# Residual/norm chain split into finer stages, layer-1 mixer fill reordered, and context turns interleaved with the first FFN up-projections

A Trainium2 kernel in Tile, reviewed for correctness before it was run.

## The reference

~~~python
import math
import jax, jax.numpy as jnp
from jax import lax
import numpy as np
D_MODEL = 1024
BATCH = 1
SEQ = 256
DEPTH = 2
GRID_W = 64
CTX_LEN = 256
MIX = 256
N_BRANCH = 4
RET_HEADS = 4
RET_HEAD_DIM = MIX // RET_HEADS
CHUNK = 128
POOL_WINDOWS = (2, 4, 8, 16)
POOL_GROUP = MIX // len(POOL_WINDOWS)
FFT_GROUPS = 4
FFT_GROUP_DIM = MIX // FFT_GROUPS
D_FF = -(-8 * D_MODEL // (3 * 256)) * 256
IN_WIDTH = 9 * MIX + N_BRANCH * D_MODEL
ROPE_BASE = 10000.0
EPS = 1e-6
kernel_name = 'hybrid_retention_conv_fourier_pool_dit_block'
def rmsnorm(x, g):
    xf = x.astype(jnp.float32)
    y = xf * lax.rsqrt(jnp.mean(xf * xf, axis=-1, keepdims=True) + EPS)
    return (y * g.astype(jnp.float32)).astype(x.dtype)
def rope_1d(x, pos):
    half = x.shape[-1] // 2
    freqs = ROPE_BASE ** (-jnp.arange(half, dtype=jnp.float32) / half)
    ang = pos[:, None] * freqs[None, :]
    cos, sin = jnp.cos(ang), jnp.sin(ang)
    x1, x2 = x[..., :half], x[..., half:]
    return jnp.concatenate([x1 * cos - x2 * sin, x1 * sin + x2 * cos], axis=-1)
def rope_2d(x, rows, cols):
    half = x.shape[-1] // 2
    return jnp.concatenate([rope_1d(x[..., :half], rows), rope_1d(x[..., half:], cols)], axis=-1)
def heads(t):
    b, n, _ = t.shape
    return t.reshape(b, n, RET_HEADS, RET_HEAD_DIM).transpose(0, 2, 1, 3).astype(jnp.float32)
def retention_direction(q, k, v, log_g, s0, strict):
    b, h, n, dk = q.shape
    dv = v.shape[-1]
    nc = n // CHUNK
    idx = jnp.arange(CHUNK, dtype=jnp.float32)
    diff = idx[:, None] - idx[None, :]
    mask = (diff > 0) if strict else (diff >= 0)
    intra = jnp.where(mask[None], jnp.exp(log_g[:, None, None] * jnp.maximum(diff, 0.0)[None]), 0.0)
    q_decay = jnp.exp(log_g[:, None] * (idx + 1.0)[None])[None, :, :, None]
    k_decay = jnp.exp(log_g[:, None] * (CHUNK - 1.0 - idx)[None])[None, :, :, None]
    chunk_decay = jnp.exp(log_g * CHUNK)[None, :, None, None]
    def to_chunks(t):
        return jnp.moveaxis(t.reshape(b, h, nc, CHUNK, t.shape[-1]), 2, 0)
    def step(state, inp):
        qc, kc, vc = inp
        scores = jnp.einsum('bhid,bhjd->bhij', qc, kc) * intra[None]
        out = (jnp.einsum('bhij,bhjv->bhiv', scores, vc)
               + jnp.einsum('bhid,bhdv->bhiv', qc, state) * q_decay)
        state = state * chunk_decay + jnp.einsum('bhjd,bhjv->bhdv', kc * k_decay, vc)
        return state, out
    state, ys = lax.scan(step, s0, (to_chunks(q), to_chunks(k), to_chunks(v)))
    return jnp.moveaxis(ys, 0, 2).reshape(b, h, n, dv), state
def bidirectional_retention(q, k, v, log_g, s_fwd0, s_bwd0):
    y_f, s_f = retention_direction(q, k, v, log_g[0], s_fwd0, False)
    flip = lambda t: t[:, :, ::-1]
    y_b, s_b = retention_direction(flip(q), flip(k), flip(v), log_g[1], s_bwd0, True)
    return y_f + flip(y_b), s_f, s_b
def retention_output(y, g):
    mu = jnp.mean(y, axis=-1, keepdims=True)
    var = jnp.mean(jnp.square(y - mu), axis=-1, keepdims=True)
    y = (y - mu) * lax.rsqrt(var + EPS)
    b, h, n, d = y.shape
    y = y.transpose(0, 2, 1, 3).reshape(b, n, h * d)
    return (y * jax.nn.silu(g.astype(jnp.float32))).astype(g.dtype)
def short_conv(p, conv_w):
    bg, cg, xv = p[..., 4 * MIX:5 * MIX], p[..., 5 * MIX:6 * MIX], p[..., 6 * MIX:7 * MIX]
    u = jnp.pad(cg * xv, ((0, 0), (1, 1), (0, 0)))
    conv = u[:, :-2] * conv_w[0] + u[:, 1:-1] * conv_w[1] + u[:, 2:] * conv_w[2]
    return bg * conv
def fourier_mix(u):
    b, n, _ = u.shape
    z = jnp.fft.fft2(u.astype(jnp.float32).reshape(b, n, FFT_GROUPS, FFT_GROUP_DIM), axes=(1, 3), norm='ortho')
    return jnp.real(z).reshape(b, n, MIX).astype(u.dtype)
def multiscale_pool(u, pool_w, pool_scale):
    b, n, _ = u.shape
    uf = u.astype(jnp.float32)
    csum = jnp.concatenate([jnp.zeros((b, 1, MIX), jnp.float32), jnp.cumsum(uf, axis=1)], axis=1)
    t = jnp.arange(n)
    outs = []
    for gi, w in enumerate(POOL_WINDOWS):
        lo = jnp.clip(t - w // 2, 0, n)
        hi = jnp.clip(t - w // 2 + w, 0, n)
        sl = slice(gi * POOL_GROUP, (gi + 1) * POOL_GROUP)
        cs = csum[:, :, sl]
        mean = (cs[:, hi] - cs[:, lo]) / (hi - lo).astype(jnp.float32)[None, :, None]
        outs.append(mean - uf[:, :, sl])
    pooled = jnp.stack(outs, axis=2)
    mixed = jnp.einsum('bngi,gio->bngo', pooled, pool_w.astype(jnp.float32)).reshape(b, n, MIX)
    return (mixed * pool_scale.astype(jnp.float32)).astype(u.dtype)
def mixer_output(p, ret_y, conv_w, pool_w, pool_scale, w_branch, w_o):
    branches = (retention_output(ret_y, p[..., 3 * MIX:4 * MIX]),
                short_conv(p, conv_w),
                fourier_mix(p[..., 7 * MIX:8 * MIX]),
                multiscale_pool(p[..., 8 * MIX:9 * MIX], pool_w, pool_scale))
    gates = jax.nn.sigmoid(p[..., 9 * MIX:])
    merged = 0.0
    for i, br in enumerate(branches):
        merged = merged + gates[..., i * D_MODEL:(i + 1) * D_MODEL] * (br @ w_branch[i])
    return merged @ w_o
def swiglu(h, w_up, w_down):
    a, u = jnp.split(h @ w_up, 2, axis=-1)
    return (jax.nn.silu(a) * u) @ w_down
def setup_inputs(seed: int = 0) -> dict:
    key = jax.random.key(seed)
    ks = jax.random.split(key, 16)
    nrm = lambda k, shape, s: jax.random.normal(k, shape, jnp.float32) * s
    base_decay = jnp.asarray(np.log(2.0 ** (5 + np.arange(RET_HEADS)) - 1.0).astype(np.float32))
    return {
        'x': nrm(ks[0], (BATCH, SEQ, D_MODEL), 1.0),
        'c': nrm(ks[1], (BATCH, D_MODEL), 1.0),
        'ctx': nrm(ks[2], (BATCH, CTX_LEN, D_MODEL), 1.0),
        'c_ctx': nrm(ks[3], (D_MODEL,), 1.0),
        'w_mod': nrm(ks[4], (DEPTH, D_MODEL, 6 * D_MODEL), 0.5 * D_MODEL ** -0.5),
        'b_mod': nrm(ks[5], (DEPTH, 6 * D_MODEL), 0.02),
        'norm_g': 1.0 + nrm(ks[6], (DEPTH, 4, D_MODEL), 0.02),
        'w_in': nrm(ks[7], (DEPTH, D_MODEL, IN_WIDTH), D_MODEL ** -0.5),
        'ret_decay': base_decay[None, None, :] + nrm(ks[8], (DEPTH, 2, RET_HEADS), 0.1),
        'conv_w': nrm(ks[9], (DEPTH, 3, MIX), 3 ** -0.5),
        'pool_w': nrm(ks[10], (DEPTH, len(POOL_WINDOWS), POOL_GROUP, POOL_GROUP), POOL_GROUP ** -0.5),
        'pool_scale': 1.0 + nrm(ks[11], (DEPTH, MIX), 0.02),
        'w_branch': nrm(ks[12], (DEPTH, N_BRANCH, MIX, D_MODEL), MIX ** -0.5),
        'w_o': nrm(ks[13], (DEPTH, D_MODEL, D_MODEL), D_MODEL ** -0.5),
        'ffn_w_up': nrm(ks[14], (DEPTH, D_MODEL, 2 * D_FF), D_MODEL ** -0.5),
        'ffn_w_down': nrm(ks[15], (DEPTH, D_FF, D_MODEL), D_FF ** -0.5),
    }
def reference(x, c, ctx, c_ctx, w_mod, b_mod, norm_g, w_in, ret_decay, conv_w, pool_w,
              pool_scale, w_branch, w_o, ffn_w_up, ffn_w_down):
    n = x.shape[1]
    ROWS = n // GRID_W
    rows = jnp.repeat(jnp.arange(ROWS, dtype=jnp.float32), GRID_W)
    cols = jnp.tile(jnp.arange(GRID_W, dtype=jnp.float32), ROWS)
    silu_c = jax.nn.silu(c)
    silu_cc = jax.nn.silu(c_ctx)
    scale_q = RET_HEAD_DIM ** -0.5
    for l in range(DEPTH):
        need_ctx = l < DEPTH - 1
        mod_l = (silu_c @ w_mod[l] + b_mod[l])[:, None, :]
        mod_c = (silu_cc @ w_mod[l] + b_mod[l])[None, None, :]
        sh1, sc1, g1, sh2, sc2, g2 = jnp.split(mod_l, 6, axis=-1)
        csh1, csc1, cg1, csh2, csc2, cg2 = jnp.split(mod_c, 6, axis=-1)
        h_lat = rmsnorm(x, norm_g[l, 0]) * (1.0 + sc1) + sh1
        h_ctx = rmsnorm(ctx, norm_g[l, 0]) * (1.0 + csc1) + csh1
        p_lat = h_lat @ w_in[l]
        p_ctx = h_ctx @ w_in[l]
        log_g = jax.nn.log_sigmoid(ret_decay[l].astype(jnp.float32))
        q_l = rope_2d(heads(p_lat[..., 0:MIX]) * scale_q, rows, cols)
        k_l = rope_2d(heads(p_lat[..., MIX:2 * MIX]), rows, cols)
        v_l = heads(p_lat[..., 2 * MIX:3 * MIX])
        q_c = heads(p_ctx[..., 0:MIX]) * scale_q
        k_c = heads(p_ctx[..., MIX:2 * MIX])
        v_c = heads(p_ctx[..., 2 * MIX:3 * MIX])
        s0 = jnp.zeros((x.shape[0], RET_HEADS, RET_HEAD_DIM, RET_HEAD_DIM), jnp.float32)
        y_c, s_f, s_b = bidirectional_retention(q_c, k_c, v_c, log_g, s0, s0)
        y_l, _, _ = bidirectional_retention(q_l, k_l, v_l, log_g, s_f, s_b)
        mix_lat = mixer_output(p_lat, y_l, conv_w[l], pool_w[l], pool_scale[l], w_branch[l], w_o[l])
        x = x + g1 * rmsnorm(mix_lat, norm_g[l, 1])
        h = rmsnorm(x, norm_g[l, 2]) * (1.0 + sc2) + sh2
        x = x + g2 * rmsnorm(swiglu(h, ffn_w_up[l], ffn_w_down[l]), norm_g[l, 3])
        if need_ctx:
            mix_ctx = mixer_output(p_ctx, y_c, conv_w[l], pool_w[l], pool_scale[l], w_branch[l], w_o[l])
            ctx = ctx + cg1 * rmsnorm(mix_ctx, norm_g[l, 1])
            hc = rmsnorm(ctx, norm_g[l, 2]) * (1.0 + csc2) + csh2
            ctx = ctx + cg2 * rmsnorm(swiglu(hc, ffn_w_up[l], ffn_w_down[l]), norm_g[l, 3])
    return x
_drawn_inputs = setup_inputs
def setup_inputs(seed=0):
    import zlib
    import numpy as np
    out = dict(_drawn_inputs(seed))
    spreads = {}
    factors = {}
    for name, (base, spread) in spreads.items():
        noise = np.random.default_rng([zlib.crc32(name.encode()), seed]).standard_normal(out[name].shape)
        drawn = base * np.exp(spread * noise) if base else spread * noise
        out[name] = __import__('jax').numpy.asarray(drawn.astype(out[name].dtype))
    for name, factor in factors.items():
        out[name] = (out[name] * factor).astype(out[name].dtype)
    return out
~~~

## The kernel before

This version passed the check below.

Parts that the change does not touch are left out, as marked.

~~~python
from contextlib import ExitStack
from functools import partial
import concourse.bass as bass
import concourse.tile as tile
from concourse import mybir
from concourse._compat import with_exitstack
F32 = mybir.dt.float32
F32R = mybir.dt.float32r
BF16 = mybir.dt.bfloat16
AF = mybir.ActivationFunctionType
ALU = mybir.AluOpType
AX = mybir.AxisListType
PSUM = bass.MemoryType.PSUM
DRAM = bass.MemoryType.DRAM
P = 128
D = 1024
KC = D // P
SEQ = 256
MIX = 256
HEADS = 4
DH = 64
NBR = 4
DFF = 2816
NF = DFF // P
DEPTH = 2
EPS = 1e-6
LOG2E = 1.4426950408889634
VROW = 528
PIECE = 33
NK = SEQ // 2 + 1
Q, K, V, G, BG, CG, XV, FU, PU, GATE = 0, 2, 4, 6, 8, 10, 12, 14, 16, 18
KEEP = 4
KEEPS = (4, 4, 4, 4)
AH = (3, 2, 2)
WARM = (2, 0.5, 0, 1)
WARM1 = 40
SOON = 12
# ... lines 38 to 43 left out
class Step:
    def __init__(self, blocks, fn, free=None, tick=True, ahead=2, lag=False):
        self.blocks, self.fn, self.tick, self.ahead, self.lag = blocks, fn, tick, ahead, lag
        self.free = blocks if free is None else free
class Weights:
    RAW, RING = 2, 4
# ... lines 50 to 68 left out
    def _load(self, b):
# ... lines 70 to 74 left out
        b.raw = self.rawp.tile([P, n], F32, tag=b.tag, name=f"raw_{b.name}")[:, : b.n]
# ... lines 76 to 78 left out
    def _split(self, b):
        if b.nth >= self.RING and not self.cutting[b.nth - self.RING].done:
            return False
        b.hi = self.ring.tile([P, 1280], F32R, tag="hi", name=f"hi_{b.name}")[:, : b.n]
        b.lo = self.ring.tile([P, 1280], F32R, tag="lo", name=f"lo_{b.name}")[:, : b.n]
# ... lines 84 to 138 left out
def kernel_body(ctx: ExitStack, tc: tile.TileContext, a: dict, out: bass.AP):
    ctx.enter_context(tc.manual_schedule())
    nc = tc.nc
    def pool(name, bufs=1, stack=ctx, **kw):
        return stack.enter_context(tc.tile_pool(name=name, bufs=bufs, reuse_waits="tile", **kw))
# ... lines 144 to 152 left out
    def bank(tag, name, shape=None, keep=False):
# ... lines 154 to 156 left out
        t = psum.tile([P, 512], F32, tag=f"bank{i}", name=name)
# ... lines 158 to 170 left out
    def load(pl, shape, src, name, eng=None, **kw):
        t = pl.tile(shape, F32, name=name, **kw)
        (eng or nc.sync).dma_start(t, src)
        return t
    def split(hi, lo, src):
        nc.scalar.activation(hi, src, AF.Copy)
        nc.vector.tensor_tensor(lo, src, hi.bitcast(F32), op=ALU.subtract)
    def mm3s(todo, last):
        for n, (i, j) in enumerate(((0, 0), (0, 1), (1, 0))):
            for m, (ps, st, mv) in enumerate(todo):
                nc.tensor.matmul(ps, lhsT=st[i], rhs=mv[j], start=False, stop=last and n == 2 and m == len(todo) - 1)
    def mm3(ps, st, mv, first, last):
        nc.tensor.matmul(ps, lhsT=st[0], rhs=mv[0], start=first, stop=False)
        nc.tensor.matmul(ps, lhsT=st[0], rhs=mv[1], start=False, stop=False)
        nc.tensor.matmul(ps, lhsT=st[1], rhs=mv[0], start=False, stop=last)
    sides = []
    def tick(n=2):
        for g in sides[:n]:
            sides.remove(g)
# ... lines 190 to 199 left out
    mhalf = cst.tile([P, 4], F32, name="mhalf")
    nc.vector.memset(mhalf, -0.5)
    two = dec.tile([P, 2 * PIECE], F32, name="two")
    nc.vector.memset(two, 2.0)
    cs = cst.tile([P, KC, 32], F32, name="cs")
    nc.vector.memset(cs, 0.0)
    csig = cst.tile([P, 2, KC], F32, name="csig")
# ... lines 207 to 210 left out
    chan = cst.tile([P, DEPTH, 2, 4], F32, name="chan")
    bsel = cst.tile([P, 2], F32, name="bsel")
    e12 = dec.tile([P, 2, 2 * PIECE], F32, name="e12")
    kexp = dec.tile([P, 2, 2], F32, name="kexp")
# ... lines 215 to 219 left out
    gscr = dram.tile([DEPTH, 2, 2, D], F32, name="gscr")
    def mod_mm(quarter, pair, raw):
        if "ps" not in mods:
            mods["ps"] = bank("m", "modps")
# ... lines 224 to 235 left out
    def mod_tiles(l, g):
        return [cst.tile([P, 2, KC], F32, name=f"{n}{l}{g}") for n in ("am", "sh")]
# ... lines 238 to 249 left out
    def cond_rows():
        src = {}
        def one():
            for s in range(2):
                src[s] = right["g"].tile([P, D], F32, tag="grow", name=f"crw{s}")
                row = a["c_row"][s : s + 1, :]
                nc.sync.dma_start(src[s], bass.AP(row.tensor, row.offset, [[0, P], [1, D]]))
        def two():
            for s in range(2):
                crow[s] = right["g"].tile([P, D], F32, tag="big", name=f"crow{s}")
                nc.scalar.activation(crow[s], src[s], AF.Sigmoid)
        def three():
            for s in range(2):
                nc.vector.tensor_tensor(crow[s], crow[s], src[s], op=ALU.mult)
        return [Step([], f, tick=False) for f in (one, two, three)]
    def rowed(l, kind, i, out, ns):
        b = Block(a["w_modt"][l, kind, i], f"mod{l}{kind}{i}", split=False)
        def fn():
            for s in range(ns):
                junk = md.tile([P, D], BF16, tag="rows", name="mjunk")
# ... lines 270 to 288 left out
    def gate_steps_of(l, which, ns):
        acc = []
        def out():
            if not acc:
                acc.append(sm.tile([P, 2, KC], F32, tag="gacc", name=f"gacc{l}{which}", bufs=2))
# ... lines 294 to 302 left out
    def gate_row(pl, l, which, s):
        t = pl.tile([P, D], F32, tag="grow", name=f"grow{l}{which}{s}", bufs=2)
# ... lines 305 to 307 left out
    vscr = [dram.tile([DEPTH * HEADS, VROW], F32, name=f"vscr{i}") for i in range(2)]
    kdec = cst.tile([P, DEPTH, 2, 2, HEADS], F32, name="kdec")
    def decays():
        n = 18
        t = lambda name: dec.tile([P, n], F32, name=name)
# ... lines 313 to 332 left out
        y = dec.tile([P, 2 * PIECE], F32, name="dy")
        nc.vector.tensor_scalar(y, e12[:, 0, :], lg[:, 0:1], None, op0=ALU.mult)
        nc.vector.scalar_tensor_tensor(y, e12[:, 1, :], lg[:, 1:2], y, op0=ALU.mult, op1=ALU.add)
        ky = dec.tile([P, DEPTH, 2, 2, HEADS], F32, name="dky")
# ... lines 337 to 343 left out
        v = dec.tile([P, 2 * PIECE], F32, name="dv")
        kf = ky.rearrange("p a b c d -> p (a b c d)")
        nc.gpsimd.tensor_tensor(kdec.rearrange("p a b c d -> p (a b c d)"), two[:, :32], kf, op=ALU.pow)
        yield
        nc.gpsimd.tensor_tensor(v, two, y, op=ALU.pow)
        yield
        for i in range(2):
# ... lines 351 to 353 left out
    def square(src, acc):
        junk = sm.tile([P, 512], BF16, tag="junk", name="junk", bufs=1)
        nc.scalar.activation(junk, src, AF.Square, scale=1.0 / 32.0, accum_out=acc)
    def rstd2(ss):
        ms = sm.tile([P, 1], F32, tag="ms", name="ms")
        nc.vector.tensor_scalar(ms, ss[:, 0:1], ss[:, 1:2], EPS, op0=ALU.add, op1=ALU.add)
        r = sm.tile([P, 1], F32, tag="rs", name="rs")
        nc.gpsimd.tensor_tensor(r, ms, mhalf[:, 0:1], op=ALU.pow)
        return r
    def pair(name):
        return sm.tile([P, 2], F32, tag="ss", name=name, bufs=6)
# ... lines 365 to 371 left out
    def cut_lows():
        while cuts:
            lo, f, hi = cuts.pop(0)
            nc.vector.tensor_tensor(lo, f, hi.bitcast(F32), op=ALU.subtract)
    def modulate(todo, s, am, sh, h, end):
        sl = slice(s * SEQ, (s + 1) * SEQ)
        fs = []
        for n, (k, src) in enumerate(todo):
            f = sm.tile([P, SEQ], F32, tag="hf", name="hf", bufs=4)
            sc, b = am[:, s, k : k + 1], sh[:, s, k : k + 1]
            if n % 2:
                nc.scalar.activation(f, src, AF.Identity, scale=sc, bias=b)
            else:
                nc.vector.tensor_scalar(f, src, sc, b, op0=ALU.mult, op1=ALU.add)
            fs.append(f)
        cut_lows()
        for (k, _), f in zip(todo, fs):
            nc.scalar.activation(h[0][k][:, sl], f, AF.Copy)
            cuts.append((h[1][k][:, sl], f, h[0][k][:, sl]))
        if end:
            cut_lows()
    def new_h(T, name):
        return [
            [hp.tile([P, T], F32R, tag=f"h{x}{k}", name=f"{name}{x}{k}") for k in range(KC)]
            for x in ("hi", "lo")
        ]
    xs = {}
    right = {}
    def flush():
        weights.flush()
    class Chain:
        def __init__(self, l, which, s, acc, ptag, hnext):
            self.l, self.which, self.s, self.acc, self.ptag, self.hnext = l, which, s, acc, ptag, hnext
            self.ts = (2 * s, 2 * s + 1)
            self.last = l == DEPTH - 1 and which == 1
            self.prod, self.rs, self.grow = {}, {}, None
        def load(self):
            self.grow = gate_row(right["g"], self.l, self.which, self.s)
        def one(self, t):
            acc = self.acc[t]
            self.prod[t] = right["g"].tile([P, 1024], F32, tag="big", name=f"prod{t}")
            ss = pair("ss")
            for n in range(2):
                square(acc[n], ss[:, n : n + 1])
                if n:
                    self.rs[t] = rstd2(ss)
                nc.vector.tensor_tensor(self.prod[t][:, halves[n]], acc[n], self.grow[:, halves[n]], op=ALU.mult)
        def two(self, t):
            ss = pair("ss2")
            for n in range(2):
                x = xs[t][:, halves[n]]
                nc.vector.scalar_tensor_tensor(
                    x, self.prod[t][:, halves[n]], self.rs[t][:, 0:1], x, op0=ALU.mult, op1=ALU.add
                )
                if self.last:
                    nc.sync.dma_start(out[t * P : (t + 1) * P, halves[n]], x)
                else:
                    square(x, ss[:, n : n + 1])
            flush()
            if not self.last:
                self.rs[t] = rstd2(ss)
        def three(self, t):
            if not self.last:
                nc.vector.tensor_scalar(self.prod[t], xs[t], self.rs[t][:, 0:1], None, op0=ALU.mult)
        def turn(self, k0):
            l, which, s = self.l, self.which, self.s
            am, sh = mods[l, 1] if which == 0 else mods[l + 1, 0]
            todo = []
            for k in (k0, k0 + 1):
                pt = bank(self.ptag, f"xt{l}{which}{s}{k}")[:, :SEQ]
                for i, t in enumerate(self.ts):
                    nc.tensor.transpose(
                        pt[:, i * P : (i + 1) * P], self.prod[t][:, k * P : (k + 1) * P], ident
                    )
                todo.append((k, pt))
            modulate(todo, s, am, sh, self.hnext(), k0 == KC - 2)
        def norms(self, ts):
            return [partial(f, t) for f in (self.one, self.two, self.three) for t in ts]
        def turns(self):
            return [partial(self.turn, k0) for k0 in range(0, KC, 2)]
    def staged(fns, wait=0):
        for _ in range(wait):
            yield
        for f in fns:
            f()
            yield
    ACC = {0: "aa", 1: "aa", 2: "bb", 3: "bm"}
    def doer(steps):
        def do(*fns):
            steps.append(Step([], lambda: [f() for f in fns], tick=False))
        return do
    def tail(steps, bl, fn, nt, chains, eager, before=None, ahead=2, keep=KEEP):
        do = doer(steps)
        m = keep - 2
        n = len(bl) - keep
        lead = 2 if before else 0
        for k, b in enumerate(bl[:lead]):
            steps.append(Step([b], partial(fn, b, k, (0, 1)), free=[], tick=False))
            do(partial(before, k))
        for k, b in enumerate(bl[:lead]):
            steps.append(Step([], partial(fn, b, k, (2, 3)), free=[b], tick=False))
            do(partial(before, lead + k))
        for k, b in enumerate(bl[:n]):
            if k < lead:
                continue
            steps.append(Step([b], partial(fn, b, k, range(nt)), tick=False))
            if before and k + lead < n:
                do(partial(before, k + lead))
        if before:
            do(*[partial(before, k) for k in range(n, len(bl))])
        passes = [(0,), (1,)] + [(2, 3)] * (nt == 4)
        for ts in passes:
            final = ts == passes[-1]
            for j, b in enumerate(bl[n:]):
                hs = [(b, 0), (b, 1)] if len(ts) > 1 or j < m else [(bl[-2], j - m), (bl[-1], j - m)]
                for t in ts:
                    run = [partial(fn, x, bl.index(x), (t,), (half,)) for x, half in hs]
                    st = Step(([b] if len(ts) > 1 or j < m else bl[-2:]) if t == 0 else [], lambda run=run: [f() for f in run], tick=t > 0)
                    st.free = [b] if t == nt - 1 and (len(ts) > 1 or j < m) else bl[-2:] if t == nt - 1 and j == keep - 1 else []
                    st.ahead, st.lag = ahead if final else 2, final and nt == 2
                    if st.lag:
                        st.ahead = 1
                    steps.append(st)
            c = chains[ts[0] // 2]
            if final and nt == 2:
                do(drain_sides, partial(c.one, 1), partial(c.three, 0))
                steps[-1].lag, steps[-1].ahead = True, 1
                do(partial(c.two, 1), partial(c.three, 1))
                steps[-1].lag = True
            elif nt == 2:
                do(lambda c=c: sides.append(staged([partial(c.one, 0), partial(c.two, 0)])))
            elif final and eager:
                do(*c.norms(ts))
            else:
                todo = c.norms(ts) + (c.turns() if ts[-1] % 2 else [])
                do(lambda todo=todo: sides.append(staged(todo)))
    extra = []
    def mixer(l, h, hnext, start=None):
        T = 512 if l == 0 else 256
        NS = T // SEQ
        NT = T // P
        ptag = ["b"]
        outer, early, late = ExitStack(), ExitStack(), ExitStack()
        P_ = {}
        steps = []
        def rt(tag, shape, name, bufs=1):
            n = 1
            for x in shape:
                n *= x
            return cut(P_["t"].tile([P, n], F32, tag=tag, name=name, bufs=bufs), shape)
        def ot(shape, name):
            return cut(P_["o"].tile([P, T + 32], F32, tag="o", name=name), shape)
        br, fix = [], {}
        vt = []
        do, at = doer(steps), partial
        def begin():
            bp = pool(f"br{l}", stack=outer)
            P_["m"] = pool(f"mg{l}", 2 if l == 0 else 4, stack=outer)
            P_["t"] = pool(f"rt{l}", stack=early)
            P_["o"] = pool(f"op{l}", 5 if l == 0 else 4, stack=early)
            for i in range(NBR):
                br.append([[bp.tile([P, T], F32R, name=f"br{l}{i}{c}{x}") for c in range(2)] for x in range(2)])
            t = P_["t"]
            vt.extend(rt(f"v{s}", [2, HEADS, DH], f"v{l}{s}") for s in range(2))
            fix["kt"] = rt("kt", [2, MIX], f"kt{l}")
            fix["pw"] = t.tile([P, 2, P], F32, name=f"pw{l}")
# ... lines 538 to 561 left out
        def center(ps, t):
            v3 = ps.rearrange("p (h d) -> p h d", d=DH)
            vm = sm.tile([P, HEADS], F32, tag="vm", name=f"vm{l}{t}")
# ... lines 565 to 573 left out
        def v_step(blks, s, tag=None):
            ps = bank(tag or ptag[0], f"vps{l}{s}", [2, MIX])
            for t in (2 * s, 2 * s + 1):
                ts = slice(t * P, (t + 1) * P)
                for k in range(KC):
                    sl = slice((k % 4) * MIX, (k % 4 + 1) * MIX)
                    w = blks[k // 4]
                    mm3(
                        ps[:, t % 2, :],
                        (h[0][k][:, ts], h[1][k][:, ts]),
                        (w.hi[:, sl], w.lo[:, sl]),
                        k == 0,
# ... lines 586 to 617 left out
        def both():
# ... lines 619 to 622 left out
            yield from retention(1)
        def vrow(i, hh, at, dims):
            row = vscr[i][l * HEADS + hh : l * HEADS + hh + 1, 0:1]
            return bass.AP(row.tensor, row.offset + at, dims)
        def retention(c):
# ... lines 628 to 693 left out
            def variance(s, ys):
# ... lines 695 to 699 left out
                ms = sm.tile([P, 4], F32, tag="vms", name="vms")
# ... lines 701 to 725 left out
        def fourier(blk, c):
            ps = proj(blk, f"fu{l}{c}")
            u = ot([NS, SEQ + 8], "fu")
            nc.vector.memset(u[:, :, SEQ : SEQ + 1], 0.0)
            nc.scalar.activation(u[:, :, :SEQ], ps.rearrange("p (s n) -> p s n", n=SEQ), AF.Copy)
            eo = ot([2 * T // 2 + NS], "eo")
            fold = [eo[:, j * NS * P : (j + 1) * NS * P].rearrange("p (s n) -> p s n", n=P) for j in range(2)]
# ... lines 733 to 736 left out
            def rest():
# ... lines 738 to 743 left out
                pf = ot([NS, 2, P], "pf")
                nc.scalar.activation(pf, pa, AF.Copy)
                yield
                f = ot([NS, SEQ], "ff")
                part = []
                for s in range(NS):
# ... lines 750 to 762 left out
                    si = sm.tile([P, SEQ], F32, tag="hf", name=f"fs{s}", bufs=4)
                    nc.scalar.activation(si[:, :n], pb[:, NK : NK + n], AF.Copy)
                    part.append(si)
                    at128 = part[0][:, NK + s : NK + s + 1]
                    nc.vector.scalar_tensor_tensor(
                        f[:, s, :NK], fix["fcn"][:, 2, :], at128, pb[:, :NK], op0=ALU.mult, op1=ALU.add
                    )
                    nc.vector.tensor_tensor(
                        f[:, s, NK:][:, ::-1], f[:, s, 1 : NK - 1], si[:, 1 : NK - 1], op=ALU.subtract
                    )
                    nc.vector.tensor_tensor(f[:, s, :NK], f[:, s, :NK], si[:, :NK], op=ALU.add)
                yield
                split(br[2][0][c], br[2][1][c], f.rearrange("p s n -> p (s n)"))
            sides.append(rest())
        PW = SEQ + 16
        def pooling(blk, c):
            inv = fix["inv"][:, c : c + 1]
            ps = proj(blk, f"pu{l}{c}")
            up = ot([NS, PW], "up")
            nc.vector.memset(up[:, :, 0:8], 0.0)
            nc.vector.memset(up[:, :, 8 + SEQ :], 0.0)
            nc.scalar.activation(up[:, :, 8 : 8 + SEQ], ps.rearrange("p (s n) -> p s n", n=SEQ), AF.Copy)
            s2 = ot([NS, PW], "s2")
            nc.vector.tensor_tensor(s2[:, :, 1:PW], up[:, :, 0 : PW - 1], up[:, :, 1:PW], op=ALU.add)
            z = ot([NS, SEQ], "z")
            at = lambda x, r, o: x[r, :, 8 + o : 8 + o + SEQ]
            lo_, hi_ = slice(0, DH), slice(DH, P)
            if c == 0:
                nc.vector.tensor_tensor(z[hi_], at(s2, hi_, -1), at(s2, hi_, 1), op=ALU.add)
                nc.vector.tensor_copy(z[lo_], at(s2, lo_, 0))
            else:
                s4 = ot([NS, PW], "s4")
                nc.vector.tensor_tensor(s4[:, :, 2 : PW - 1], s2[:, :, 1 : PW - 2], s2[:, :, 3:PW], op=ALU.add)
                nc.vector.tensor_tensor(z[lo_], at(s4, lo_, -2), at(s4, lo_, 2), op=ALU.add)
                nc.vector.tensor_tensor(
                    s2[hi_, :, 4 : PW - 3], s4[hi_, :, 2 : PW - 5], s4[hi_, :, 6 : PW - 1], op=ALU.add
                )
                nc.vector.tensor_tensor(z[hi_], at(s2, hi_, -4), at(s2, hi_, 4), op=ALU.add)
            nc.vector.tensor_tensor(z, z, inv.to_broadcast([P, NS, SEQ]), op=ALU.mult)
            nc.vector.tensor_tensor(z, z, up[:, :, 8 : 8 + SEQ], op=ALU.subtract)
            def rest():
# ... lines 804 to 808 left out
                f = ot([T], "pmf")
                nc.scalar.activation(f, pm, AF.Copy, scale=chan[:, l, c, 3:4])
                split(br[3][0][c], br[3][1][c], f)
            sides.append(rest())
        r3 = lambda x: x.rearrange("p (s n) -> p s n", n=SEQ)
        cv = {}
        def conv_cg(blk, c):
            ps = proj(blk, f"cg{l}{c}")
            cv["c"] = ot([T], "cgs")
            nc.scalar.activation(cv["c"], ps, AF.Copy)
        def conv_xv(blk, c):
            ps = proj(blk, f"xv{l}{c}")
# ... lines 821 to 824 left out
            w = ot([T], "cv")
            nc.scalar.activation(r3(w), u[:, :, 0:SEQ], AF.Copy, scale=chan[:, l, c, 0:1])
            for j in (1, 2):
                nc.vector.scalar_tensor_tensor(
# ... lines 829 to 836 left out
        def w_in(cb):
            return Block(a["w_in"][l, cb], f"in{l}{cb}")
        def add(fn, cb, *args):
            b = w_in(cb)
            steps.append(Step([b], lambda: fn(b, *args)))
        def add_many(fn, bl):
            steps.append(Step(bl, lambda: fn(bl)))
        def set_tag(t):
            ptag[0] = t
        def v_blocks():
            return [Block(a["w_v"][l, i], f"v{l}{i}") for i in range(2)]
        def qkg_steps(c):
            add(rotated, K + c, False, c)
            add(rotated, Q + c, True, c)
            add(g_step, G + c, c)
        def conv_steps(c):
            add(conv_cg, CG + c, c)
            add(conv_xv, XV + c, c)
            add(conv_bg, BG + c, c)
        mg, merged = {}, {}
        acc = {}
        def gate(blk, m, i):
            ps = proj(blk, f"gate{l}{m}{i}")
            sg = P_["m"].tile([P, T], F32, tag="sg", name="sg", bufs=2)
            nc.scalar.activation(sg, ps, AF.Sigmoid)
            pb = bank("b", f"pb{l}{m}{i}")[:, :T]
            for c in range(2):
                sl = slice(1024 + c * P, 1024 + (c + 1) * P)
                mm3(pb, (blk.hi[:, sl], blk.lo[:, sl]), (br[i][0][c], br[i][1][c]), c == 0, c == 1)
            if m not in mg:
                mg[m] = P_["m"].tile([P, T], F32, tag="mg", name="mg")
                nc.vector.tensor_tensor(mg[m], sg, pb, op=ALU.mult)
            else:
                nc.vector.tensor_tensor(sg, sg, pb, op=ALU.mult)
                nc.vector.tensor_tensor(mg[m], mg[m], sg, op=ALU.add)
        def close_early():
# ... lines 873 to 877 left out
            if l == 0:
                decp.close()
                xp = pool("xp", side="right")
                right["g"] = pool("gp", 2, side="right")
                for t in range(4):
                    src = a["x"] if t < 2 else a["ctx"]
                    xs[t] = load(xp, [P, D], src[(t % 2) * P : (t % 2 + 1) * P, :], f"xr{t}")
        def merge(m):
            parts = [P_["l"].tile([P, T], F32R, name=f"m{x}{l}{m}") for x in ("h", "l")]
            split(*parts, mg.pop(m))
            merged[m] = parts
        lead = 2 if l == 0 else 3
        GATES = [(m, i) for i in (1, 2, 3, 0) for m in range(lead)]
        GATES += [(m, i) for m in range(lead, KC) for i in (1, 2, 3, 0)]
        NFILL = 2
        seen = {}
        def gate_steps(todo):
            for m, i in todo:
                b = Block(a["w_gate"][l, m, i], f"gt{l}{m}{i}", 1280)
                steps.append(Step([b], lambda b=b, m=m, i=i: gate(b, m, i)))
                seen[m] = seen.get(m, 0) + 1
                if seen[m] == NBR:
                    if m == 0:
                        do(close_early)
                    do(at(merge, m))
        steps.append(Step([], begin, tick=False, ahead=-1 if l == 0 else 2))
        if l == 0:
            vps, kps, qps = {}, {}, {}
            def clear():
# ... lines 907 to 910 left out
                ends = [x for i in range(2) for x in (vps[i].rearrange("p a b -> p (a b)"), kps[i])]
                z_ = lambda ps, first: nc.tensor.matmul(ps, lhsT=z[:, :P], rhs=z, start=first, stop=False)
                for n, rounds in enumerate(WARM):
                    for i in range(int(4 * rounds)):
                        z_(ends[i % 4], n == 0 and i < 4)
                    if n == 2:
                        for i in range(2):
# ... lines 918 to 920 left out
            def v_part(w, quarter, s):
                todo = []
                for t in (2 * s, 2 * s + 1):
                    ps, ts = vps[s][:, t % 2, :], slice(t * P, (t + 1) * P)
                    for k in (2 * quarter, 2 * quarter + 1):
                        sl = slice(k % 4 * MIX, (k % 4 + 1) * MIX)
                        todo.append((ps, (h[0][k][:, ts], h[1][k][:, ts]), (w.hi[:, sl], w.lo[:, sl])))
                for n, (i, j) in enumerate(((0, 0), (1, 0), (0, 1))):
                    for m, (ps, st, mv) in enumerate(todo):
                        nc.tensor.matmul(ps, lhsT=st[i], rhs=mv[j], start=False, stop=quarter == 3 and n == 2 and m == 3)
                if quarter == 3:
                    for j in range(2):
                        center(vps[s][:, j, :], 2 * s + j)
            def qk_part(w, quarter, isq, c, s):
                cols, ps = slice(s * SEQ, (s + 1) * SEQ), (qps if isq else kps)[c]
                todo = []
                for k in (2 * quarter, 2 * quarter + 1):
                    sl = slice(k % 4 * MIX + c * P, k % 4 * MIX + (c + 1) * P)
                    todo.append((ps[:, cols], (w.hi[:, sl], w.lo[:, sl]), (h[0][k][:, cols], h[1][k][:, cols])))
                mm3s(todo, quarter == 3 and s == 1)
                if quarter == 3 and s == 1:
                    rotate(ps, isq, c)
            steps += start(rt, ot, v_part, qk_part, fixed, clear())
            do(keep_not)
            for c in range(2):
                add(g_step, G + c, c)
            for c in range(2):
                add(fourier, FU + c, c)
                conv_steps(c)
            for c in range(2):
                add(pooling, PU + c, c)
        else:
            do(lambda: set_tag("a"))
            do(fixed)
            conv_steps(0)
            conv_steps(1)
            add(fourier, FU, 0)
            add(fourier, FU + 1, 1)
            gate_steps(GATES[:NFILL])
            do(drain_sides, lambda: set_tag("b"))
            add_many(lambda b: [v_step(b, s) for s in range(2)], v_blocks())
            qkg_steps(0)
            qkg_steps(1)
            for c in range(2):
                add(pooling, PU + c, c)
        def wo(blk, m, ts, hs=(0, 1)):
            for t in ts:
                if t not in acc:
                    acc[t] = [bank(ACC[t][n], f"wo{l}{t}{n}") for n in range(2)]
                st = [x[:, t * P : (t + 1) * P] for x in merged[m]]
                for n in hs:
                    mm3(acc[t][n], st, (blk.hi[:, halves[n]], blk.lo[:, halves[n]]), m == 0, m == KC - 1)
        chains = [Chain(l, 0, s, acc, "ab"[s], hnext) for s in range(NS)]
        gate_steps(GATES[NFILL if l else 0 :])
        do(*[c.load for c in chains])
        bl = [Block(a["w_o"][l, m], f"wo{l}{m}") for m in range(KC)]
        tail(steps, bl, wo, NT, chains, True, ahead=AH[l], keep=KEEPS[l])
        def close():
            late.close()
            outer.close()
        return steps, close, chains
    def ffn(l, h, hnext, before, chains):
        T = 512 if l == 0 else 256
        NS = T // SEQ
        outer, early, late = ExitStack(), ExitStack(), ExitStack()
        P_ = {}
        sh_, sl_, sc_ = [], [], []
        steps = []
        do, at = doer(steps), partial
        def begin():
            P_["s"] = pool(f"s{l}", stack=outer)
            P_["t"] = pool(f"ft{l}", 2, stack=early)
        pps = {}
        def up_mm(blk, b, cols, tag, ks=range(KC)):
            if b not in pps:
                pps[b] = bank(tag, f"up{l}{b}")[:, :T]
            for k in ks:
# ... lines 998 to 1006 left out
        def up_a(f):
            sg = P_["t"].tile([P, T], F32, tag="sg", name="fsg")
# ... lines 1009 to 1011 left out
        def up_u(f):
            sg, u = sgs.pop(f), pps[NF + f]
            sf = P_["t"].tile([P, SEQ], F32, tag="sf", name="sf")
            nc.vector.tensor_tensor(sf, sg[:, :SEQ], u[:, :SEQ], op=ALU.mult)
            if NS == 2:
                sc = P_["s"].tile([P, SEQ], F32, name=f"sc{f}")
                nc.vector.tensor_tensor(sc, sg[:, SEQ:], u[:, SEQ:], op=ALU.mult)
                sc_.append(sc)
            hi = P_["s"].tile([P, SEQ], F32R, name=f"shi{f}")
            lo = P_["s"].tile([P, SEQ], F32R, name=f"slo{f}")
            split(hi, lo, sf)
            sh_.append(hi)
            sl_.append(lo)
        def up_block(b):
            return Block(a["w_up"][l, b], f"up{l}{b}")
        fs = list(range(NF))
        if NS == 2:
            lat, ctx_ = slice(0, SEQ), slice(SEQ, T)
            first = [(f, b, up_block(b)) for f in fs[:2] for b in (f, NF + f)]
            for n, (f, b, blk) in enumerate(first):
                tag = "a"
                steps.append(Step([blk], lambda blk=blk, b=b, tag=tag: up_mm(blk, b, lat, tag), free=[]))
                if n == 2:
                    do(at(chains[1].turn, 0))
            do(*[at(chains[1].turn, k0) for k0 in range(2, KC, 2)])
            do(before, begin)
            for f, b, blk in first:
                def fn(f=f, b=b, blk=blk):
                    up_mm(blk, b, ctx_, None)
                    (up_a if b == f else up_u)(f)
                steps.append(Step([], fn, free=[blk]))
            fs = fs[2:]
        else:
            first = [(b, up_block(b)) for b in (0, NF)]
            turn = chains[0].turn
            steps.append(Step([blk for _, blk in first], lambda: warm(WARM1, "b"), free=[], tick=False, ahead=0))
            def up_first(k0):
                for b, blk in first:
                    up_mm(blk, b, slice(0, T), "b", (k0, k0 + 1))
            do(at(turn, 0), at(turn, 2), at(turn, 4), at(up_first, 0), at(turn, 6), *[at(up_first, k) for k in (2, 4, 6)])
            steps[-1].ahead = 0
            do(before, begin)
            steps.append(Step([], lambda: (up_a(0), up_u(0)), free=[blk for _, blk in first]))
            fs = fs[1:]
        for f in fs:
            for b in (f, NF + f):
                blk = up_block(b)
                def fn(f=f, b=b, blk=blk):
                    up_mm(blk, b, slice(0, T), "b")
                    (up_a if b == f else up_u)(f)
                steps.append(Step([blk], fn))
        acc, csplit = {}, {}
        def ctx_split(k):
            hi = P_["c"].tile([P, SEQ], F32R, tag="chi", name="chi")
            lo = P_["c"].tile([P, SEQ], F32R, tag="clo", name="clo")
            split(hi, lo, sc_[k])
            csplit[k] = (hi, lo)
        def down(blk, k, ts, hs=(0, 1)):
            for t in ts:
                if t not in acc:
                    acc[t] = [bank(ACC[t][n], f"dn{l}{t}{n}") for n in range(2)]
                if t == 2 and k not in csplit:
                    ctx_split(k)
                part = (sh_[k], sl_[k]) if t < 2 else csplit[k]
# ... lines 1076 to 1081 left out
        ends = [Chain(l, 1, s, acc, "ab"[s], hnext) for s in range(NS)]
        do(*[c.load for c in ends])
        if NS == 2:
            do(mid)
        bl = [Block(a["w_down"][l, k], f"dn{l}{k}") for k in range(NF)]
        tail(steps, bl, down, T // P, ends, l == 1, ctx_split if NS == 2 else None, ahead=AH[2], keep=KEEPS[l + 2])
# ... lines 1088 to 1091 left out
        return steps, close
    def weave(steps, extra, first, last):
        res, extra, n, put = [], list(extra), 0, 0
        total = len(extra)
        for st in steps:
            res.append(st)
            if st.blocks:
                n += 1
                while extra and put < total * (n - first) / (last - first):
                    res.append(extra.pop(0))
                    put += 1
# ... lines 1103 to 1108 left out
    def get_h(key, T):
        def fn():
            if key not in h:
                h[key] = new_h(T, f"h{key}")
# ... lines 1113 to 1115 left out
    def begin(rt, ot, v_part, qk_part, fixed, clear):
# ... lines 1117 to 1126 left out
        def x_sums(t):
            ss = pair("ss0")
            for n in range(2):
                if t % 2:
                    junk = md.tile([P, D], BF16, tag="rows", name="xjunk")[:, :512]
# ... lines 1132 to 1138 left out
        def x_scale(t):
            for n in range(2):
# ... lines 1141 to 1143 left out
                else:
                    nc.scalar.activation(x, x, AF.Copy, scale=sc)
        def x_norm(ts, between=lambda: None):
            for t in ts:
                x_sums(t)
# ... lines 1149 to 1172 left out
        def mod_part(quarter, pair, blk):
            ps = mod_mm(quarter, pair, blk.raw)
            if pair == 3:
                rows[quarter] = md.tile([P, 512], F32, tag="rows", name="modrows")[:, :P]
                nc.scalar.activation(rows[quarter], ps, AF.Copy)
        def add(*fns, blocks=(), free=None):
            steps.append(Step(list(blocks), lambda: [f() for f in fns], free=free, tick=False, ahead=0))
        def mod_step(quarter, pair, *fns):
            b = Block(a["w_mod"][quarter, pair], f"mod00{quarter}{pair}", split=False)
            add(partial(mod_part, quarter, pair, b), *fns, blocks=[b])
        vb = [Block(a["w_v"][0, i], f"v0{i}") for i in range(2)]
        kb = [Block(a["w_k0"][i], f"k0{i}") for i in range(2)]
        qb = [Block(a["w_q0"][i], f"q0{i}") for i in range(2)]
        def part(fn, quarter, bl, free, *args):
            b = bl[quarter // 2]
            add(partial(fn, b, quarter, *args), blocks=[b], free=[b] if free and quarter % 2 else [])
        V_ = lambda q, s: part(v_part, q, vb, s == 1, s)
        K_ = lambda q, c, s: part(qk_part, q, kb, c * s == 1, False, c, s)
        Q_ = lambda q, c, s: part(qk_part, q, qb, c * s == 1, True, c, s)
# ... lines 1192 to 1199 left out
        raw0 = [ring.tile([P, 1280], F32R, tag=("hi", "lo")[j % 2], name=f"mod0{j}")[:, :D].bitcast(F32) for j in range(4)]
        class First:
            def __init__(self, j):
                self.raw = raw0[j]
        def first_step(j, *fns):
            add(partial(mod_part, 0, j, First(j)), *fns)
        def first_load(j):
# ... lines 1207 to 1367 left out
def kernel(**inputs):
# ... lines 1369 to 1374 left out
    for name, x in feed.items():
        arrays[f"in_{name}"] = x
        args[name] = nc.dram_tensor(f"in_{name}", x.shape, mybir.dt.from_np(x.dtype), kind="ExternalInput").ap()
    out = nc.dram_tensor("out_0", (SEQ, D), F32, kind="ExternalOutput").ap()
# ... lines 1379 to 1383 left out
~~~

## The change

The change shortens the stalls at phase boundaries. The two-tile residual chain is cut into `add`, `scale_of` and `three` so the two tiles overlap, and one chain's final scaling moves to ScalarE. In layer 1 the Fourier projections go first, so six gate blocks instead of two can fill PE while the context chain drains; a `made` list makes Fourier gates wait for their operand. In the layer-0 FFN, each pair of context transposes is followed by the up-projection matmuls that consume the pair before it.

~~~diff
--- before.py
+++ after.py
@@ -403,9 +403,10 @@
         def __init__(self, l, which, s, acc, ptag, hnext):
             self.l, self.which, self.s, self.acc, self.ptag, self.hnext = l, which, s, acc, ptag, hnext
             self.ts = (2 * s, 2 * s + 1)
             self.last = l == DEPTH - 1 and which == 1
-            self.prod, self.rs, self.grow = {}, {}, None
+            self.prod, self.rs, self.ss, self.grow = {}, {}, {}, None
+            self.busy = l == 0 and which == 1 and s == 1
         def load(self):
             self.grow = gate_row(right["g"], self.l, self.which, self.s)
         def one(self, t):
             acc = self.acc[t]
@@ -415,10 +416,10 @@
                 square(acc[n], ss[:, n : n + 1])
                 if n:
                     self.rs[t] = rstd2(ss)
                 nc.vector.tensor_tensor(self.prod[t][:, halves[n]], acc[n], self.grow[:, halves[n]], op=ALU.mult)
-        def two(self, t):
-            ss = pair("ss2")
+        def add(self, t):
+            ss = self.ss[t] = pair("ss2")
             for n in range(2):
                 x = xs[t][:, halves[n]]
                 nc.vector.scalar_tensor_tensor(
                     x, self.prod[t][:, halves[n]], self.rs[t][:, 0:1], x, op0=ALU.mult, op1=ALU.add
@@ -426,13 +427,21 @@
                 if self.last:
                     nc.sync.dma_start(out[t * P : (t + 1) * P, halves[n]], x)
                 else:
                     square(x, ss[:, n : n + 1])
+        def scale_of(self, t):
+            if not self.last:
+                self.rs[t] = rstd2(self.ss[t])
+        def two(self, t):
+            self.add(t)
             flush()
-            if not self.last:
-                self.rs[t] = rstd2(ss)
+            self.scale_of(t)
         def three(self, t):
-            if not self.last:
+            if self.last:
+                return
+            if self.busy:
+                nc.scalar.activation(self.prod[t], xs[t], AF.Copy, scale=self.rs[t][:, 0:1])
+            else:
                 nc.vector.tensor_scalar(self.prod[t], xs[t], self.rs[t][:, 0:1], None, op0=ALU.mult)
         def turn(self, k0):
             l, which, s = self.l, self.which, self.s
             am, sh = mods[l, 1] if which == 0 else mods[l + 1, 0]
@@ -445,9 +454,17 @@
                     )
                 todo.append((k, pt))
             modulate(todo, s, am, sh, self.hnext(), k0 == KC - 2)
         def norms(self, ts):
-            return [partial(f, t) for f in (self.one, self.two, self.three) for t in ts]
+            if len(ts) == 1:
+                (t,) = ts
+                return [partial(self.one, t), lambda: (self.two(t), self.three(t)), lambda: None]
+            if self.busy:
+                return [partial(f, t) for f in (self.one, self.two, self.three) for t in ts]
+            t, u = ts
+            todo = [(self.one, t), (self.one, u), (self.add, t), (self.scale_of, t), (self.add, u)]
+            todo += [(self.three, t), (self.scale_of, u), (self.three, u)]
+            return [partial(f, x) for f, x in todo]
         def turns(self):
             return [partial(self.turn, k0) for k0 in range(0, KC, 2)]
     def staged(fns, wait=0):
         for _ in range(wait):
@@ -521,8 +538,9 @@
             return cut(P_["t"].tile([P, n], F32, tag=tag, name=name, bufs=bufs), shape)
         def ot(shape, name):
             return cut(P_["o"].tile([P, T + 32], F32, tag="o", name=name), shape)
         br, fix = [], {}
+        made = []
         vt = []
         do, at = doer(steps), partial
         def begin():
             bp = pool(f"br{l}", stack=outer)
@@ -772,8 +790,9 @@
                     )
                     nc.vector.tensor_tensor(f[:, s, :NK], f[:, s, :NK], si[:, :NK], op=ALU.add)
                 yield
                 split(br[2][0][c], br[2][1][c], f.rearrange("p s n -> p (s n)"))
+                made.append(c)
             sides.append(rest())
         PW = SEQ + 16
         def pooling(blk, c):
             inv = fix["inv"][:, c : c + 1]
@@ -855,8 +874,10 @@
             add(conv_bg, BG + c, c)
         mg, merged = {}, {}
         acc = {}
         def gate(blk, m, i):
+            while i == 2 and len(made) < 2:
+                tick()
             ps = proj(blk, f"gate{l}{m}{i}")
             sg = P_["m"].tile([P, T], F32, tag="sg", name="sg", bufs=2)
             nc.scalar.activation(sg, ps, AF.Sigmoid)
             pb = bank("b", f"pb{l}{m}{i}")[:, :T]
@@ -888,9 +909,9 @@
             merged[m] = parts
         lead = 2 if l == 0 else 3
         GATES = [(m, i) for i in (1, 2, 3, 0) for m in range(lead)]
         GATES += [(m, i) for m in range(lead, KC) for i in (1, 2, 3, 0)]
-        NFILL = 2
+        NFILL = 6
         seen = {}
         def gate_steps(todo):
             for m, i in todo:
                 b = Block(a["w_gate"][l, m, i], f"gt{l}{m}{i}", 1280)
@@ -951,12 +972,12 @@
                 add(pooling, PU + c, c)
         else:
             do(lambda: set_tag("a"))
             do(fixed)
-            conv_steps(0)
-            conv_steps(1)
-            add(fourier, FU, 0)
-            add(fourier, FU + 1, 1)
+            for c in range(2):
+                add(fourier, FU + c, c)
+            for c in range(2):
+                conv_steps(c)
             gate_steps(GATES[:NFILL])
             do(drain_sides, lambda: set_tag("b"))
             add_many(lambda b: [v_step(b, s) for s in range(2)], v_blocks())
             qkg_steps(0)
@@ -1027,20 +1048,23 @@
         fs = list(range(NF))
         if NS == 2:
             lat, ctx_ = slice(0, SEQ), slice(SEQ, T)
             first = [(f, b, up_block(b)) for f in fs[:2] for b in (f, NF + f)]
-            for n, (f, b, blk) in enumerate(first):
-                tag = "a"
-                steps.append(Step([blk], lambda blk=blk, b=b, tag=tag: up_mm(blk, b, lat, tag), free=[]))
-                if n == 2:
-                    do(at(chains[1].turn, 0))
-            do(*[at(chains[1].turn, k0) for k0 in range(2, KC, 2)])
-            do(before, begin)
             for f, b, blk in first:
-                def fn(f=f, b=b, blk=blk):
-                    up_mm(blk, b, ctx_, None)
-                    (up_a if b == f else up_u)(f)
-                steps.append(Step([], fn, free=[blk]))
+                steps.append(Step([blk], lambda blk=blk, b=b: up_mm(blk, b, lat, "a"), free=[]))
+            def up_ctx(k0):
+                for f, b, blk in first:
+                    up_mm(blk, b, ctx_, None, (k0, k0 + 1))
+                    if k0 == KC - 2:
+                        (up_a if b == f else up_u)(f)
+            turn = chains[1].turn
+            do(at(turn, 0), before, begin)
+            for k0 in range(0, KC, 2):
+                todo = [at(turn, k0 + 2)] if k0 + 2 < KC else []
+                last = k0 == KC - 2
+                steps.append(
+                    Step([], lambda fns=todo + [at(up_ctx, k0)]: [f() for f in fns], free=[x for _, _, x in first] if last else [], tick=last)
+                )
             fs = fs[2:]
         else:
             first = [(b, up_block(b)) for b in (0, NF)]
             turn = chains[0].turn
~~~

## The check

The check is the build for the chip, then a run in the instruction-level simulator with its race detector on. The run must end, and the outputs must be finite and agree with the reference within bounds. The ways it can end:

A. it passes
B. a data race: two accesses to the same memory (SBUF, PSUM or DRAM) that nothing orders, a PSUM bank conflict among them
C. a semaphore race: a wait that different increments can meet, or an increment or clear that is not ordered with a wait and can change what the wait sees
D. deadlock or hang: instructions wait on each other for ever, whether the build finds the cycle, the simulator stops, or the run times out
E. NaN or inf turns up in an output or on the way
F. wrong values: finite, but they differ from the reference by more than the check allows
G. a read of memory that was never written or still holds another tile's data, or an access out of bounds
H. the build refuses the kernel: no space, an operand or instruction that the hardware rules do not allow, or a check of the builder such as low-precision accumulation
I. the chip stops the program with an error

## The review, before the run

**FFN layer 0, operand order.** `modulate` defers low parts: `cuts.append(...)` is emptied by the next `modulate`, or at once when `k0 == KC - 2`.
- `up_ctx(0)` runs after `turn(2)`, which cuts the lows of k=0,1. `up_ctx(2)` follows `turn(4)`, and `up_ctx(4)` follows `turn(6)`.
- `turn(6)` also flushes itself, so `up_ctx(6)` is safe.
- `hf` has 4 slots. Each turn takes 2 and the previous 2 are released by the cut.

**FFN layer 0, PSUM.** Four `pps` tiles are taken with tag "a", one bank each. The latent group of every bank closes before its context group starts. A start flag clears written-bits for the whole bank but leaves data, as the Trainium skill's "PSUM — Partial Sum Buffer" page states, so finished latent sums survive. The four open context groups sit in separate banks. The transposes use "b", whose accumulators were evacuated by the eager `norms((2, 3))`.

**FFN layer 0, weights and pools.** `RING` is 4 and all four first blocks stay pinned until the last step, whose `free` names all four. No later block is needed before then. `_split` returns False while the ring is full, so prefetch only defers. `before, begin` now runs after `turn(0)`; the remaining turns use `prod`, `sm`, PSUM and `hp`, not the closed mixer pools. `up_a` first needs `P_["t"]` after `begin`.

**Chain stages.**
- The single-tile list keeps three stages, `lambda: None` included. Chain 0 therefore still has 3+4=7 stages against 8 ticks in pass (2, 3).
- `rs` lifetimes in the new order: the second `rs[t]` is made after `add(t)` used the first, and `rs[u]` is used before it is replaced. At most two are live.
- `ss` pairs (6 slots) are consumed promptly.
- `flush()` is dropped only on the non-busy two-tile path. Most steps use weights without any chain, so the runner must flush by itself. The lagged `nt == 2` path still calls `two`.
- `AF.Copy` with a per-partition scale is already used for `chan`. The numerics are the same product in fp32.

**Gate wait.** `while i == 2 and len(made) < 2: tick()` could spin only if no Fourier generator were pending. Both Fourier steps precede every gate in both layers, and each generator appends to `made` after its split. Layer 1's first six gates are i=1 and i=2 for m=0..2. That gives three `mg` tiles against 4 buffers. Conv operands are projected and combined in the preceding steps.

**Layer-1 `ot` slots (4 buffers).** Assume the two-at-a-time rotating tick and the visible yields.
- After both Fourier steps, `eo0` (its `mid` part), `eo1` and `pf0` are live.
- `cgs` makes four.
- In `conv_xv`, `u` would be a fifth, so it waits until the next `rest()` stage has read `pf0` or `eo0`. `cgs` dies once `u` is formed, so `w` fits in the fourth slot.
- It is likely to build, provided slots come from a free pool.

**Least trusted place.** The Fourier `rest()` generators now start beside the context chain's first stages. At that moment `acc[2]` and `acc[3]` occupy "bb" and "bm". If the first tick comes after the Fourier step, it runs `one(2)` and then the first part of `rest()`, before `one(3)`. If `pa` took tag "m", its PE write would wait for a release that sits behind its own ScalarE copy, which is a build-time deadlock. Tag "a" is free by then, and the next "b" in rotation is an `acc[2]` bank just evacuated. The tag of `pa` is in omitted lines. Projections are on "a" here, and the only visible "m" uses are `modps` and `acc[3]`, so "a" or "b" looks likelier. A later gate's `bank("b")` comes after both `one` stages.

**Sharing `hf`.** `si` uses the same tag as deferred `f` tiles. Fourier work now mostly precedes the turns, so this overlap shrinks compared with the passing version.

Chances: A 74%, B 2%, C 1%, D 13%, E 1%, F 3%, G 4%, H 2%, I 0%.

Forecast: A

## The result

The version read memory that it had not written, or went out of bounds.

~~~text
RuntimeError: Attempt to read data for sbuf tensor br1310_6652 (id: 1174) accessed memory that's potentially conflicting with
  - shi4_4216 (line 1041, id: 681)
~~~

## The repair

A later version passed the same check. Against the failing version:

~~~diff
--- before.py
+++ after.py
@@ -633,18 +633,19 @@
             qk["g", c] = gs
             if c == 0:
                 sides.append(both())
         def both():
             if l == 0:
                 yield
             yield from retention(0)
             yield
             yield from retention(1)
+            made.append("ret")
         def vrow(i, hh, at, dims):
             row = vscr[i][l * HEADS + hh : l * HEADS + hh + 1, 0:1]
             return bass.AP(row.tensor, row.offset + at, dims)
         def retention(c):
             kT, qT, gs, kt = qk["k", c], qk["q", c], qk["g", c], fix["kt"]
             off = [slice(j * DH, (j + 1) * DH) for j in range(2)]
             qd = rt("qd", [2, SEQ], f"qd{l}{c}")
             dm = [rt(f"dm{j}", [2, SEQ], f"dm{l}{c}{j}") for j in range(2)]
             for j in range(2):
@@ -869,19 +870,19 @@
             add(rotated, Q + c, True, c)
             add(g_step, G + c, c)
         def conv_steps(c):
             add(conv_cg, CG + c, c)
             add(conv_xv, XV + c, c)
             add(conv_bg, BG + c, c)
         mg, merged = {}, {}
         acc = {}
         def gate(blk, m, i):
-            while i == 2 and len(made) < 2:
+            while i == 2 and not {0, 1} <= set(made) or i == 0 and "ret" not in made:
                 tick()
             ps = proj(blk, f"gate{l}{m}{i}")
             sg = P_["m"].tile([P, T], F32, tag="sg", name="sg", bufs=2)
             nc.scalar.activation(sg, ps, AF.Sigmoid)
             pb = bank("b", f"pb{l}{m}{i}")[:, :T]
             for c in range(2):
                 sl = slice(1024 + c * P, 1024 + (c + 1) * P)
                 mm3(pb, (blk.hi[:, sl], blk.lo[:, sl]), (br[i][0][c], br[i][1][c]), c == 0, c == 1)
             if m not in mg:
@@ -901,22 +902,22 @@
                 xp = pool("xp", side="right")
                 right["g"] = pool("gp", 2, side="right")
                 for t in range(4):
                     src = a["x"] if t < 2 else a["ctx"]
                     xs[t] = load(xp, [P, D], src[(t % 2) * P : (t % 2 + 1) * P, :], f"xr{t}")
         def merge(m):
             parts = [P_["l"].tile([P, T], F32R, name=f"m{x}{l}{m}") for x in ("h", "l")]
             split(*parts, mg.pop(m))
             merged[m] = parts
-        lead = 2 if l == 0 else 3
+        lead = 2 if l == 0 else 4
         GATES = [(m, i) for i in (1, 2, 3, 0) for m in range(lead)]
         GATES += [(m, i) for m in range(lead, KC) for i in (1, 2, 3, 0)]
-        NFILL = 6
+        NFILL = 4
         seen = {}
         def gate_steps(todo):
             for m, i in todo:
                 b = Block(a["w_gate"][l, m, i], f"gt{l}{m}{i}", 1280)
                 steps.append(Step([b], lambda b=b, m=m, i=i: gate(b, m, i)))
                 seen[m] = seen.get(m, 0) + 1
                 if seen[m] == NBR:
                     if m == 0:
                         do(close_early)
~~~

## Which parts matter

Each of these was run through the same check:

- only the part of the repair at lines 642 to 642 (from `def vrow(i, hh, at, dims):`) of the failing version: read memory that it had not written, or went out of bounds, as before
- only the part of the repair at lines 910 to 913 (from `lead = 2 if l == 0 else 3`) of the failing version: passed the check

## Why

**The tile in the message.** The names come from `name=f"br{l}{i}{c}{x}"`, so `br1310` is layer 1, branch 3 (pooling), channel half c=1, x=0, the high part. In `gate` it is `br[3][0][1]`, the moving operand of the first matmul of the c=1 `mm3`. `shi4` is a SwiGLU tile of the FFN, allocated in `up_u`. The gate read bytes that still belonged to it because nothing had yet been written to `br1310`.

**Who writes it.** `pooling` does not write the branch tile in its own step. It ends in `sides.append(rest())`, and only `rest` runs `split(br[3][0][c], br[3][1][c], f)`. `rest` moves forward when a tick or `drain_sides` reaches it. The mixer's list has no `drain_sides` between pooling and these gates, and `tick(n=2)` takes only `sides[:n]`. Correctness therefore depends on how many steps lie between `pooling` for c=1 and the first gate with i=3. Nothing else orders the two: the new wait tests `i == 2` only.

**The count.** In layer 1 the pooling steps come last, followed directly by `gate_steps(GATES[NFILL if l else 0 :])`. The mixer's own list has these gates between the last pooling step and gate (0,3):
- Before, lead 3 and NFILL 2: (2,1), (0,2), (1,2), (2,2), which is four.
- Failing, lead 3 and NFILL 6: none. `GATES[6]` is (0,3).
- Layer 0, lead 2, all gates after pooling: (0,1), (1,1), (0,2), (1,2), which is four.

In the failing version, by the printed lines, up to three generators were pending: `both()` from retention and two pooling `rest()`s. The last one had just been queued. The c=0 matmuls precede the c=1 ones in the gate, and the message names c=1. This fits the first pooling `rest` having finished and the second not. The read is emitted before any write, so no dependency exists to make it wait.

**The repair.** `lead` 4 and `NFILL` 4 for layer 1 is the cure; applied alone, it passed. The fill becomes (0..3, 1). After pooling come (0..3, 2), so four gates again precede (0,3). The split is then emitted before its reader, and the check is not merely silenced. The repair still has no wait for i=3, so the order is restored by distance and not by a test.

`made.append("ret")` alone failed as before. It is meant for a wait that the old `gate` line does not have; there it merely adds to the count in `len(made)`, and does nothing for i=3.

The new `gate` condition concerns retention (i=0). Its distance from pooling had also fallen, from seven gates to three, and the repair makes it eight. That guard was not needed for the passing run. Rewriting the i=2 test as a set keeps its meaning once "ret" is also in `made`.

**Not settled.** The body of `tick`, the yields in the pooling `rest`, and the runner's order of tick and step are left out, so the exact tick count is not shown. Which gate with i=3 raised the message is not stated. Whether the failing version's retention gates would also have read early was not run. Nor were `NFILL = 2` with the rest of the change, or an i=3 wait.

## On a chip

Yes. By the code, the gate's matmuls are issued before the pooling split with nothing to hold them, so the PE would multiply leftover FFN data into the merged branches and give wrong output, with no error expected. This rests on the code and the simulator message; no chip run is shown.

## The review in hindsight

The review forecast a pass and gave G 4%. The step that stopped short is "Layer 1's first six gates are i=1 and i=2 for m=0..2." The sentence is true, and the review checked operands for those six, but it never asked what `GATES[6:]` begins with. It did not check the operands of the gates after pooling.

The printed code showed the hazard. `add(pooling, PU + c, c)` adds the last layer-1 steps before `gate_steps(GATES[NFILL if l else 0 :])`, the next gate is (0,3), and `pooling` ends in `sides.append(rest())` with the `split` into `br[3]` inside. Comparing four gates of distance before with none after needs none of the omitted lines.

The "Gate wait" paragraph asked whether the loop could spin and checked the six fill gates. It did not ask why i=2 gets a wait while i=3 and i=0, whose operands are also written by side generators, get none. The place named as least trusted, the PSUM tag of `pa`, was not the fault.

## What to carry to other kernels

When producers finish in background generators advanced by ticks and no wait orders them with their consumers, the number of steps between producer and consumer is part of the correctness. If a change moves steps from one side of a producer to the other, list what now follows every such producer and compare the distance, and the number of generators that share the ticks, with the version that passed. If one consumer gains an explicit wait, check each sibling consumer fed by the same mechanism.
